# A change to a kernel

A Trainium2 kernel in raw Bass. Each change is traced through the code before it is run; then its result is given, and at the end why.

## The inputs

From the reference program:

~~~python
D_MODEL = 1024
BATCH = 1
SEQ = 512
DEPTH = 2
N_MIXERS = 2
N_RET = (DEPTH + 1) // 2
N_S5 = DEPTH // 2
RET_HEADS = 4
RET_DK = D_MODEL // RET_HEADS
RET_DV = 2 * RET_DK
RET_QK = RET_HEADS * RET_DK
RET_V = RET_HEADS * RET_DV
RET_PROJ = 2 * RET_QK + 2 * RET_V
RET_CHUNK = 128
ROPE_BASE = 10000.0
S5_GROUP = 16
S5_GROUPS = D_MODEL // S5_GROUP
S5_STATE = 64
DT_MIN = 1e-3
DT_MAX = 1e-1
D_FF = 2816
CONV_W = 3
EPS = 1e-6
GRID_W = 64
CTX_LEN = 256
N_FOURIER_GROUPS = 4
FOURIER_GROUP_DIM = D_MODEL // 8
FOURIER_WIDTH = N_FOURIER_GROUPS * FOURIER_GROUP_DIM
N_SGU_HEADS = 4
SGU_HEAD_DIM = D_MODEL // 8
SGU_WIDTH = N_SGU_HEADS * SGU_HEAD_DIM
CHUNK = 128
EVEN_IN_WIDTH = FOURIER_WIDTH + 2 * SGU_WIDTH
EVEN_OUT_WIDTH = FOURIER_WIDTH + SGU_WIDTH
NA_HEADS = 16
NA_HEAD_DIM = D_MODEL // NA_HEADS
WIN_H = 8
WIN_W = 16
N_MOD = 6
NEG_INF = -1e30
N_EVEN = (DEPTH + 1) // 2
N_ODD = DEPTH // 2
_drawn_inputs = setup_inputs
def setup_inputs(seed=0):
    out = dict(first_inputs(seed))
    for name, value in second_inputs(seed + 1).items():
        if name != "x":
            out[name + "_2"] = value
    return out
def setup_inputs(seed=0):
    import zlib
    import numpy as np
    out = dict(_drawn_inputs(seed))
    spreads = {}
    factors = {'s5_lam_re': 8.0,
     's5_c_im': 2.816,
     'ffn_conv_b': 5.138,
     'even_b_s_2': 3.402,
     'odd_q_g_2': 8.0,
     'odd_k_g_2': 8.0,
     'odd_rpb_2': 8.0,
     'ffn_conv_b_2': 8.0}
    for name, (base, spread) in spreads.items():
        noise = np.random.default_rng([zlib.crc32(name.encode()), seed]).standard_normal(out[name].shape)
        drawn = base * np.exp(spread * noise) if base else spread * noise
        out[name] = __import__('jax').numpy.asarray(drawn.astype(out[name].dtype))
    for name, factor in factors.items():
        out[name] = (out[name] * factor).astype(out[name].dtype)
    return out
~~~

## The kernel

This version passes the check below. Parts that the changes do not touch are left out, as marked.

~~~python
import math
from contextlib import ExitStack
import numpy as np
import concourse.bass as bass
from concourse import mybir
F = mybir.dt.float32
R = mybir.dt.float32r
I32 = mybir.dt.int32
ALU = mybir.AluOpType
ACT = mybir.ActivationFunctionType
AX = mybir.AxisListType.X
P = 128
# ... lines 13 to 51 left out
    def up(self, *names):
        self.n += self.step
        for name in names:
            assert self.known or name not in self.at, name
            assert not self.known or self.at[name] == self.n, name
            self.at[name] = self.n
        return self.h, self.step
    def mark(self, name):
        self.at[name] = self.n
    def of(self, name):
        if not self.known:
            return self.h, self.at.get(name, 0)
        return self.h, self.at[name]
# ... lines 65 to 67 left out
    def then_inc(self, h, k):
        return self
# ... lines 70 to 73 left out
    def wait_ge(self, h, v):
        if v > self.waited.get(id(h), 0):
            self.waited[id(h)] = v
            if self.e is not None:
                self.e.wait_ge(h, v)
    def matmul(self, *a, **k):
        return Nothing() if self.e is None else self.e.matmul(*a, **k)
# ... lines 81 to 84 left out
    def tensor_tensor(self, *a, **k):
        return Nothing() if self.e is None else self.e.tensor_tensor(*a, **k)
    def tensor_tensor_reduce(self, *a, **k):
        return Nothing() if self.e is None else self.e.tensor_tensor_reduce(*a, **k)
    def tensor_tensor_scan(self, *a, **k):
        return Nothing() if self.e is None else self.e.tensor_tensor_scan(*a, **k)
# ... lines 91 to 106 left out
def build(nc, d):
    top = ExitStack()
    with top:
# ... lines 110 to 113 left out
        vec, act, pool, pe = (Done(sem(f"{n}_done")) for n in ("vec", "act", "pool", "pe"))
# ... lines 115 to 118 left out
        BK = [top.enter_context(nc.psum_tensor(f"bk{i}", [P, 512], F)) for i in range(4)]
        turns = top.enter_context(nc.psum_tensor("turns", [P, 4, 512], F))
# ... lines 121 to 149 left out
        ssq = at("ssq", 131072, [P, L])
        rs = at("rs", 133120, [P, L])
# ... lines 152 to 160 left out
        Z = 141312
# ... lines 162 to 188 left out
        bank = [None] * 8
        def claim(e, b):
            if bank[b] is not None:
                done, name = bank[b]
                e.wait_ge(*done.of(name))
        AHEAD = [("high", 0), ("high", 1), ("high", 2), ("high", 3)] + [(w, k + 4 * (w == "high")) for k in range(4) for w in ("low", "high")] + \
                [("low", k) for k in range(4, 8)]
        def gemm(e, tag, w0, n_out, nk, xh, xl, xw, t, banks, frees, pair=False, hn=None, after_pair=lambda: None):
# ... lines 197 to 238 left out
            for m in range(m0, n_out):
                bi = banks[m % len(banks)]
# ... lines 241 to 303 left out
        def lo(e, u, sums=True):
            while split.lo <= min(u, len(plan) - 1):
# ... lines 306 to 311 left out
                e.tensor_tensor(wl[i % NH][:, :], raw[i % NR][:, :], wh[i % NH][:, :].bitcast(F), ALU.subtract).then_inc(*vec.up(("lo", i)))
# ... lines 313 to 327 left out
        def mod_step(e):
# ... lines 329 to 349 left out
            if f % 8 == 7:
                part = f // 8
                for ms, c in sets:
# ... lines 353 to 364 left out
                    add.then_inc(*vec.up(("mod", ms, part)))
        def need_mod(e, ms, part):
# ... lines 367 to 369 left out
            e.wait_ge(*vec.of(("mod", ms, part)))
# ... lines 371 to 384 left out
        def token_sums(e, b, src, w, start, stop, c0=0):
# ... lines 386 to 389 left out
        def row_sums(e, b, src, start, stop, c0=0):
# ... lines 391 to 393 left out
        def spread_rows(e, n):
            for g in range(4):
                claim(e, 4 + g)
            e.wait_ge(*vec.of(("rs", n.tag)))
# ... lines 398 to 427 left out
        def norm_add(e, n, j):
            e.wait_ge(*act.of(("sq", n.tag, j)))
            e.wait_ge(*pool.now())
            e.tensor_tensor(n.ssq[:, :n.t], n.ssq[:, :n.t], n.tm[j % 2][:, :n.t], ALU.add).then_inc(*pool.up(("ss", n.tag, j)))
        def busy(e, n, b=7):
            claim(e, b)
            for _ in range(n):
                e.matmul(BK[b][:, 0:128], con("ident"), cst[:, 0:128], start=True, stop=True)
            bank[b] = None
        def norm_sum(e, n, b, between=2, halves=0):
# ... lines 438 to 440 left out
            if n in (n_ce, n_f2, n_cf2, n_o, n_co):
                e.wait_ge(*pool.of(("ss", n.tag, 7)))
                token_sums(e, b, n.ssq[:, :n.t], w, True, True).then_inc(*pe.up(("ms", n.tag)))
# ... lines 444 to 457 left out
        def norm_turn(e, n, b, last=None):
            if n.wide:
                busy(e, 3)
            e.wait_ge(*vec.of(("rs", n.tag)))
# ... lines 462 to 470 left out
        def norm_inverse(e, n):
            e.wait_ge(*act.of(("root", n.tag)))
            e.reciprocal(n.st, n.st).then_inc(*vec.up(("rs", n.tag)))
# ... lines 474 to 495 left out
        def norm_low(e, n, j):
            e.wait_ge(*act.of(("hh", n.tag, j)))
            if n.columns:
                e.tensor_tensor(n.hl[:, j, :], n.pr[j % 2][:, :], n.hh[:, j, :].bitcast(F), ALU.subtract).then_inc(*vec.up(("h", n.tag, j)))
                return
            e.scalar_tensor_tensor(out=n.hl[:, j, :n.t], in0=n.xs[j % len(n.xs)][:, :n.t], scalar=mod(n.ms, n.parts[0], j), in1=n.hh[:, j, :n.t].bitcast(F),
                                   op0=ALU.add, op1=ALU.subtract).then_inc(*vec.up(("h", n.tag, j)))
# ... lines 503 to 535 left out
        def add_to(e, tag, m, b, x, t, ms, part):
            e.wait_ge(*pe.of((tag, m)))
            e.wait_ge(*vec.of(("mod", ms, part)))
            e.scalar_tensor_tensor(out=x[:, m, :t], in0=BK[b][:, :t], scalar=mod(ms, part, m), in1=x[:, m, :t],
                                   op0=ALU.mult, op1=ALU.add).then_inc(*vec.up(("x", tag, m)))
        def add_last(e, tag, b, x, ms, part):
            e.wait_ge(*pe.of((tag, 7)))
            e.wait_ge(*vec.of(("mod", ms, part)))
# ... lines 544 to 547 left out
        def trig_vec(e, tag, th, k, beside=lambda: None):
# ... lines 549 to 551 left out
            e.tensor_scalar(k, k, 12582912.0, None, ALU.subtract).then_inc(*vec.up())
# ... lines 553 to 597 left out
        sh, sl = triangle("Sh", stacked(Z + 53248)), triangle("Sl", stacked(Z + 61440))
# ... lines 599 to 611 left out
        def first_pe(e):
# ... lines 613 to 658 left out
            e.wait_ge(*vec.of(("rs", "r")))
# ... lines 660 to 674 left out
            bank[5] = (act, ("root", "r"))
            bank[6] = (act, ("half", 6))
            bank[7] = (act, ("half", 7))
# ... lines 678 to 710 left out
        def first_vec(e):
# ... lines 712 to 722 left out
            def low(k):
                e.wait_ge(*act.of(("hh", "r", k)))
                e.scalar_tensor_tensor(out=HL[:, k, :], in0=n_r.xs[k % 4][:, :], scalar=mod(0, 0, k), in1=HH[:, k, :].bitcast(F),
                                       op0=ALU.add, op1=ALU.subtract).then_inc(*vec.up(("h", "r", k)))
# ... lines 727 to 735 left out
            e.reciprocal(n_r.st, n_r.st).then_inc(*vec.up(("rs", "r")))
# ... lines 737 to 747 left out
        def ret_pe(e):
# ... lines 749 to 767 left out
            def scores(h):
                e.wait_ge(*vec.of(("ql", h, 3)))
                for mt in range(4):
                    b = 4 + mt % 2
                    n = L - 128 * mt
                    keys, rows = slice(mt * 128, mt * 128 + 128), slice(mt * 128, L)
                    claim(e, b)
# ... lines 775 to 779 left out
                    bank[b] = (vec, ("st", h, mt))
            def values(h):
                for j in range(4):
                    claim(e, GB[j])
                    e.wait_ge(*vec.of(("vl", h, 3)))
                    for mt in range(4):
                        e.wait_ge(*vec.of(("sl", h, mt)))
                        o, w = BK[GB[j]][:, mt * 128:L], slice(j * 128, j * 128 + 128)
# ... lines 788 to 791 left out
                    bank[GB[j]] = (act, ("O", h, j))
            def mean(h):
                claim(e, 4)
                e.wait_ge(*pool.of(("osum", h, 3)))
                e.matmul(BK[4][:, :], con("one512"), ssq[:, :], start=True, stop=True).then_inc(*pe.up(("mean", h)))
                bank[4] = (vec, ("oc", h, 3))
            def var(h):
                claim(e, 5)
                e.wait_ge(*pool.of(("vsum", h, 3)))
                token_sums(e, 5, ssq, con("one512")[:, 0:1], True, True).then_inc(*pe.up(("var", h)))
                bank[5] = (act, ("oroot", h))
            def turned(h):
                e.wait_ge(*vec.of(("ors", h)))
                spread(e, 5, ret_st(h), 4).then_inc(*pe.up(("oturned", h)))
                bank[5] = (vec, ("on", h, 3))
# ... lines 807 to 834 left out
        def ret_act(e):
# ... lines 836 to 886 left out
            def squares(h):
                for j in range(4):
                    e.wait_ge(*vec.of(("oc", h, j)))
                    if j == 0:
                        e.wait_ge(*pe.of(("mean", h)))
                        e.activation(ssq[:, :], r.O[:, 0, :], ACT.Square).then_inc(*act.up(("osq", h, 0)))
# ... lines 893 to 945 left out
        def ret_vec(e):
# ... lines 947 to 953 left out
            def rotate(h, w):
                t1, t2 = BK[2 * w], BK[2 * w + 1]
# ... lines 956 to 961 left out
                e.tensor_tensor(ra[:, :], t1[:, :], r.cos[:, :], ALU.mult).then_inc(*vec.up())
                e.tensor_tensor(rb[:, :], t2[:, :], r.sin[:, :], ALU.mult).then_inc(*vec.up())
                e.wait_ge(*vec.now())
                e.tensor_tensor(r.qk[:, 2 * w, :], ra[:, :], rb[:, :], ALU.subtract).then_inc(*vec.up())
                e.wait_ge(*vec.now())
                e.tensor_tensor(ra[:, :], t1[:, :], r.sin[:, :], ALU.mult).then_inc(*vec.up())
                e.tensor_tensor(rb[:, :], t2[:, :], r.cos[:, :], ALU.mult).then_inc(*vec.up(("rotb", h, w)))
                e.wait_ge(*vec.now())
                e.tensor_tensor(r.qk[:, 2 * w + 1, :], ra[:, :], rb[:, :], ALU.add).then_inc(*vec.up(("rot", h, w)))
            def qk_low(h, i):
                e.wait_ge(*act.of(("qh", h, i)))
                e.tensor_tensor(r.ql[h][:, i, :], r.qk[:, i, :], r.qh[:, i, :].bitcast(F), ALU.subtract).then_inc(*vec.up(("ql", h, i)))
            def v_low(h):
                for tt in range(4):
                    e.wait_ge(*act.of(("vh", h, tt)))
                    e.tensor_tensor(r.vl[:, tt, :], BK[VB[tt]][:, :], r.vh[:, tt, :].bitcast(F), ALU.subtract).then_inc(*vec.up(("vl", h, tt)))
            def s_low(h, mt):
# ... lines 979 to 981 left out
                e.tensor_tensor(r.Sl[h][mt][:, :], (tm + pr)[mt][:, :L - 128 * mt], r.Sh[h][mt][:, :].bitcast(F),
                                ALU.subtract).then_inc(*vec.up(("sl", h, mt)))
# ... lines 984 to 992 left out
            def centred(h):
                e.wait_ge(*pe.of(("mean", h)))
                e.wait_ge(*act.of(("O", h, 3)))
                for j in range(4):
                    e.tensor_tensor(r.O[:, j, :], r.O[:, j, :], BK[4][:, :], ALU.subtract).then_inc(*vec.up(("oc", h, j)))
# ... lines 998 to 1007 left out
            def low(h, j):
                e.wait_ge(*act.of(("oh", h, j)))
                e.tensor_tensor(r.low[h][:, j, :], r.O[:, j, :], r.high[h][:, j, :].bitcast(F), ALU.subtract).then_inc(*vec.up(("ol", h, j)))
# ... lines 1011 to 1070 left out
        def ret_pool(e):
# ... lines 1072 to 1075 left out
            for h in range(4):
                e.wait_ge(*pe.of(("var", h - 1) if h else ("turned", "r")))
                for j in range(1, 4):
                    e.wait_ge(*act.of(("O", h, j)))
                    e.wait_ge(*pool.now())
                    e.tensor_tensor(ssq[:, :], r.O[:, 0, :] if j == 1 else ssq[:, :], r.O[:, j, :], ALU.add).then_inc(*pool.up(("osum", h, j)))
                for j in range(1, 4):
                    e.wait_ge(*act.of(("osq", h, j)))
                    e.wait_ge(*pool.now())
                    e.tensor_tensor(ssq[:, :], ssq[:, :], pr[j % 2][:, :], ALU.add).then_inc(*pool.up(("vsum", h, j)))
# ... lines 1086 to 1095 left out
        def ffn_pe(e, f, beside=lambda e, *key: None, after_pair=lambda: None):
            w0 = W_FFN[f.li]
            for bi, (j0, n) in enumerate(f.blocks):
                for j in range(j0, j0 + n):
                    beside(e, "up", j)
                    b0 = 2 * (j % 2)
                    run(gemm(e, (f.tag, "up", j), w0 + 3 * j0 + 2 * (j - j0), 2, 8, lambda k: f.hn.hh[:, k, :f.t], lambda k: f.hn.hl[:, k, :f.t],
                             h_of(f.hn), f.t, [b0, b0 + 1],
                             lambda m: (vec, ("pr", f.tag, j)) if m else (vec, ("conv", f.tag, j)), pair=(j == 0), hn=f.hn if f.hn.wide else None, after_pair=after_pair))
                for m in gemm(e, (f.tag, "dn", bi), w0 + 3 * j0 + 2 * n, 8, n, lambda k: f.gh[:, k, :], lambda k: f.gl[:, k, :],
                              lambda e, k: e.wait_ge(*vec.of(("gl", f.tag, j0 + k))), f.t, [0, 1, 2, 3],
                              lambda m: (vec, ("x", (f.tag, "dn", bi), m))):
                    beside(e, "dn", bi, m)
            end(pe, f.tag)
        def ffn_act(e, f, beside=lambda e, *key: None):
            for bi, (j0, n) in enumerate(f.blocks):
                for j in range(j0, j0 + n):
# ... lines 1113 to 1127 left out
                    if bi:
                        e.wait_ge(*pe.of(((f.tag, "dn", bi - 1), 7)))
# ... lines 1130 to 1132 left out
                for m in range(8):
                    hi(e, last_unit((f.tag, "dn", bi), m, n) + 2)
                    if m == 2 and f.nxt in (n_s5, n_fin) and bi == len(f.blocks) - 1:
                        preload(e)
                    if m == 7 and f.nxt is n_s5 and bi == len(f.blocks) - 1:
                        last_square(e, n_s5, (f.tag, "dn", bi))
                    elif f.nxt is n_fin and bi == len(f.blocks) - 1:
# ... lines 1140 to 1143 left out
                    elif f.nxt is not None and bi == len(f.blocks) - 1:
                        if f.t == LC and m:
                            norm_square(e, f.nxt, m - 1, vec, ("x", (f.tag, "dn", bi), m - 1))
                        if f.t == L or m == 7:
                            norm_square(e, f.nxt, m, vec, ("x", (f.tag, "dn", bi), m))
                    beside(e, "dn", bi, m)
            end(act, f.tag)
        def ffn_vec(e, f, beside=lambda e, *key: None):
            t = f.t
            for bi, (j0, n) in enumerate(f.blocks):
                for j in range(j0, j0 + n):
# ... lines 1155 to 1177 left out
                    e.tensor_tensor(f.gl[:, j - j0, :], p[:, :t], f.gh[:, j - j0, :].bitcast(F), ALU.subtract).then_inc(*vec.up(("gl", f.tag, j)))
# ... lines 1179 to 1182 left out
                for m in range(8):
                    lo(e, last_unit((f.tag, "dn", bi), m, n) + 2, False)
                    if m == 7 and bi == len(f.blocks) - 1 and f.nxt in (n_s5, n_fin):
                        add_last(e, (f.tag, "dn", bi), 3, f.x, f.ms, 5)
                    else:
                        add_to(e, (f.tag, "dn", bi), m, m % 4, f.x, t, f.ms, 5)
                    beside(e, "dn", bi, m)
# ... lines 1190 to 1209 left out
        s.C = at("C", T0, [P, 32, 64])
        s.S = at("S", T0 + 8192, [P, 32, 64])
        s.a0 = at("a0", T0 + 16896, [P, 32, 64])
# ... lines 1213 to 1216 left out
        def tables_vec(e, part):
# ... lines 1218 to 1230 left out
            if part == 0:
# ... lines 1232 to 1236 left out
            def powers(n):
# ... lines 1238 to 1243 left out
                tt(s.PW[:, 0, 1 + n:1 + 2 * n, :], u0, u1, ALU.subtract)
# ... lines 1245 to 1247 left out
            def double(co, si, c, s_):
# ... lines 1249 to 1251 left out
                tt(co, z(7), z(8), ALU.subtract)
# ... lines 1253 to 1256 left out
            if part == 1:
# ... lines 1258 to 1264 left out
            if part == 2:
                powers(2)
                powers(4)
            if part == 3:
                ts(s.PW[:, 2:4, :, :], s.PW[:, 0:2, :, :], -1.0, None, ALU.mult, None)
                vec.mark("s5pw")
                ts(z(11), ar, 1.0, None, ALU.subtract, None)
# ... lines 1272 to 1275 left out
            if part == 4:
# ... lines 1277 to 1282 left out
                tt(z(16), z(16), z(17), ALU.subtract)
                tt(z(16), z(16), z(12), ALU.mult)
                vec.mark("s5coef")
            if part == 5:
                double(z(18), z(19), z(6), z(5))
                double(z(10), z(11), z(18), z(19))
            if part == 6:
                double(s.tz[:, 0, 0, :], s.tz[:, 1, 0, :], z(10), z(11))
                turn(0)
            if part == 7:
                turn(1)
                turn(2)
            if part == 8:
# ... lines 1296 to 1298 left out
        def tables_act(e, part):
            z = s.z
            if part == 0:
# ... lines 1302 to 1304 left out
            if part == 1:
# ... lines 1306 to 1309 left out
        def piece_pe(e, bt):
            q0 = 4 * bt
            for ri in range(2):
                claim(e, 6 + ri)
                e.wait_ge(*pool.of(("ET", bt)))
                for q in range(4):
                    mm = e.transpose(BK[6 + ri][:, q * 128:q * 128 + 128], s.ET[:, ri, q, :, :].rearrange("p s i -> p (s i)"), con("ident"))
                mm.then_inc(*pe.up(("Et", bt, ri)))
                bank[6 + ri] = (act, ("Et", bt, ri))
            for hf in range(2):
                claim(e, 4 + hf)
            e.wait_ge(*pool.of(("CA", bt)))
            flat = s.bc[:, :, :, :].rearrange("p r t i -> p (r t i)")
            for ri in range(2):
                for q in range(4):
                    for hf in range(2):
                        rows = slice(64 * hf, 64 * hf + 64)
                        c = ri * 512 + (q0 + q) * 16
                        mm = e.matmul(BK[4 + hf][32 * q:32 * q + 32, 0:128], flat[rows, c:c + 32],
                                      s.CA[rows, ri, q, 0:8, :].rearrange("p k i -> p (k i)"), start=(ri == 0), stop=(ri == 1))
                        if q == 3 and ri == 1:
                            mm.then_inc(*pe.up(("Kt", bt, hf)))
            for hf in range(2):
                bank[4 + hf] = (vec, ("skip", bt, hf))
        def piece_act(e, bt):
            for ri in range(2):
                e.wait_ge(*pe.of(("Et", bt, ri)))
                if bt:
                    e.wait_ge(*d_e[ri].of(("e", bt - 1, ri)))
                e.activation(s.stg[:, ri, :], BK[6 + ri][:, :], ACT.Copy).then_inc(*act.up(("Et", bt, ri)))
                e.wait_ge(*act.now())
                e.dma_start(E_d[bt, :, ri * 512:ri * 512 + 512], s.stg[:, ri, :]).then_inc(*d_e[ri].up(("e", bt, ri)))
# ... lines 1342 to 1356 left out
        def tables_pool(e):
# ... lines 1358 to 1368 left out
            br, bi = s.bc[:, 0, :, :], s.bc[:, 1, :, :]
            u0, u1 = (s.stg[:, q, :].rearrange("p (a b) -> p a b", b=16) for q in range(2))
            tt(u0, bi, fi, ALU.mult)
            tt(u1, br, fi, ALU.mult)
            tt(br, br, fr, ALU.mult)
            tt(bi, bi, fr, ALU.mult)
            tt(br, br, u0, ALU.subtract)
            tt(bi, bi, u1, ALU.add, "s5bb")
            def chain(a0, a1, p, nk, rr, ii, b0, *names):
                t_ = s.tp[:, :, 0:nk, :]
                tt(a0, p[0], rr, ALU.mult)
                tt(t_, p[1], ii, ALU.mult)
                tt(a0, a0, t_, ALU.subtract)
                tt(a1, p[b0], ii, ALU.mult)
                tt(t_, p[b0 + 1], rr, ALU.mult)
# ... lines 1384 to 1405 left out
            for ri in range(2):
                e.wait_ge(*d_e[ri].of(("e", 7, ri)))
            e.wait_ge(*pool.now())
            e.memset(s.C[:, :, 0:1], 1.0).then_inc(*pool.up())
            e.memset(s.S[:, :, 0:1], 0.0).then_inc(*pool.up())
            for q in range(6):
# ... lines 1412 to 1414 left out
                C0, S0, C1, S1, t_ = s.C[:, :, 0:n], s.S[:, :, 0:n], s.C[:, :, n:2 * n], s.S[:, :, n:2 * n], s.tt[:, :, 0:n]
                tt(C1, C0, c, ALU.mult)
                tt(t_, S0, si, ALU.mult)
                tt(C1, C1, t_, ALU.subtract)
# ... lines 1419 to 1423 left out
            e.tensor_copy(s.a0[:, :, :], s.z(0).unsqueeze(2).to_broadcast([P, 32, 64])).then_inc(*pool.up())
            e.wait_ge(*pool.now())
            e.memset(s.a0[:, :, 0:1], 0.0).then_inc(*pool.up("s5turns"))
        s.Ux = at("Ux", Z, [P, 64, 64])
        s.EB = [at(f"EB{i}", Z + (16384 + 4096 * i if i < 4 else 66048), [P, 1024]) for i in range(5)]
        s.EB += [at(f"EB{5 + i}", 16384 + 4096 * i, [P, 1024]) for i in range(4)]
        s.wr = at("wr", CS, [P, 512])
        s.wi = at("wi", CS + 2048, [P, 512])
        s.zr = [at(f"zr{i}", Z + 57856 + 2048 * i, [P, 8, 64]) for i in range(2)]
        s.zi = [at(f"zi{i}", Z + 61952 + 2048 * i, [P, 8, 64]) for i in range(2)]
# ... lines 1434 to 1440 left out
        LOADS = [("E", 0), ("E", 1), ("M", 0), ("M", 1), ("E", 2), ("E", 3), ("M", 2), ("M", 3), ("E", 4), ("E", 5), ("F", 0), ("F", 1), ("F", 2),
                 ("E", 6), ("E", 7), ("M", 4), ("M", 5), ("F", 3), ("M", 6), ("M", 7), ("F", 4), ("F", 5), ("F", 6), ("F", 7)]
        PLACES = [0, 1, 2, 3, 4, 0, 1, 2, 3, 4, 0, 1, 2, 7, 8, 5, 6, 3, 4, 0, 1, 2, 7, 8]
        SLOT = dict(zip(LOADS, PLACES))
# ... lines 1445 to 1449 left out
        def y_banks(qr):
            return (2, 3) if qr % 2 == 0 else (6, 7)
        def first_three(e):
            u0 = open_units(("glu", 0), W_GLU, 2)
            open_units(("glu", 1), W_GLU + 2, 2)
            def product(w, k, last):
                u, b, c = u0 + w, BK[w][:, :], slice(k * 128, k * 128 + 128)
# ... lines 1457 to 1461 left out
            def ready(w):
                claim(e, w)
# ... lines 1464 to 1477 left out
                product(2, k, k == 7)
            claim(e, 3)
            e.wait_ge(*act.of(("hi", u0 + 3)))
            e.wait_ge(*vec.of(("lo", u0 + 3)))
            for k in range(8):
                product(3, k, k == 7)
            for w in range(4):
                bank[w] = (vec, ("glu", w // 2)) if w % 2 else (act, ("sig", w // 2))
        def s5_pe(e):
            norm_sum(e, n_s5, 5)
            norm_turn(e, n_s5, 5)
            g = gemm(e, "s5u", W_S5, 8, 8, lambda k: HH[:, k, :], lambda k: HL[:, k, :], h_of(n_s5), L, U_BANKS, lambda m: (act, ("u", m)), pair=True, hn=n_s5)
            def past(qr):
                for ri in range(2):
                    claim(e, 4 + ri)
                for bt in (2 * qr, 2 * qr + 1):
                    sl = SLOT["E", bt]
                    e.wait_ge(*d_eb[sl].of(("E", bt)))
                    e.wait_ge(*d_ux[bt].of(("ux", bt)))
                    for ri in range(2):
                        for q in range(4):
                            for hf in range(2):
                                c0 = ri * 512 + q * 128 + 64 * hf
                                o = (4 * (bt % 2) + q) * 64
                                mm = e.matmul(BK[4 + ri][64 * hf:64 * hf + 64, o:o + 64], s.EB[sl][:, c0:c0 + 64],
                                              s.Ux[:, 2 * (4 * bt + q) + hf, :], start=True, stop=True)
                    mm.then_inc(*pe.up(("E", bt)))
                for ri in range(2):
                    bank[4 + ri] = (vec, ("in", qr))
            def own(qr):
                for b in y_banks(qr):
                    claim(e, b)
                for i, bt in enumerate((2 * qr, 2 * qr + 1)):
                    sl = SLOT["M", bt]
                    e.wait_ge(*d_eb[sl].of(("M", bt)))
                    for gg in range(8):
                        o = (4 * i + gg // 2) * 64
                        for hf in range(2):
                            c0 = gg * 128 + 64 * hf
                            mm = e.matmul(BK[y_banks(qr)[gg % 2]][64 * hf:64 * hf + 64, o:o + 64], s.EB[sl][:, c0:c0 + 64],
                                          s.Ux[:, 8 * bt + gg, :], start=(i == 0 and gg < 2), stop=False)
                    mm.then_inc(*pe.up(("M", bt)))
            def out(qr):
# ... lines 1521 to 1527 stand in the diff
                                rows = slice(64 * hf, 64 * hf + 64)
                                o = (4 * i + q) * 64
                                mm = e.matmul(BK[y_banks(qr)[hf]][:, o + 1:o + 64], s.EB[sl][rows, (4 * ri + q) * 128:(4 * ri + q) * 128 + 128],
                                              zz[qr % 2][rows, 4 * i + q, 0:63], start=False, stop=(i == 1 and q == 3 and ri == 1))
                                if q == 3 and ri == 1:
                                    mm.then_inc(*pe.up(("F", bt, hf), *([("F", bt)] if hf else [])))
                for hf in range(2):
                    bank[y_banks(qr)[hf]] = (act, ("y", qr, hf))
            for _ in range(2):
                next(g)
            past(0)
            own(0)
            for _ in range(2):
                next(g)
            past(1)
            own(1)
            run(g)
# ... lines 1545 to 1555 stand in the diff
                b0 = 2 * (m % 2)
                run(gemm(e, ("glu", m), W_GLU + 2 * m, 2, 8, lambda k: HH[:, k, :], lambda k: HL[:, k, :],
                         lambda e, k: e.wait_ge(*vec.of(("yl", k))), L, [b0, b0 + 1],
                         lambda w: (vec, ("glu", m)) if w else (act, ("sig", m))))
            end(pe, "s5")
        def s5_act(e):
            norm_act(e, n_s5, 5)
            def u(m):
                hi(e, last_unit("s5u", m, 8) + 2)
                e.wait_ge(*pe.of(("s5u", m)))
                if m >= 4:
                    e.wait_ge(*d_u[m - 4].of(("u", m - 4)))
                else:
                    e.wait_ge(*vec.of(("h", "s5", 7)))
                e.activation(s.uS[m % 4][:, :].rearrange("p (s c) -> p c s", s=8), BK[U_BANKS[m]][:, :].rearrange("p (c s) -> p c s", s=8),
# ... lines 1571 to 1573 left out
            def y(qr):
                for hf in range(2):
                    e.wait_ge(*pe.of(("F", 2 * qr + 1)))
                    e.wait_ge(*pe.of(("s5u", 7)))
                    e.activation(s.Yx[:, 16 * qr + hf:16 * qr + 16:2, :], BK[y_banks(qr)[hf]][:, :].rearrange("p (g c) -> p g c", c=64),
                                 ACT.Copy).then_inc(*act.up(("y", qr, hf)))
                e.wait_ge(*act.now())
                e.dma_start(Y_d[2 * qr:2 * qr + 2].rearrange("m p x -> p m x"),
                            s.Yx[:, 16 * qr:16 * qr + 16, :].rearrange("p (m g) c -> p m (g c)", m=2)).then_inc(*d_y[qr].up(("y", qr)))
# ... lines 1583 to 1596 left out
            for qr in range(4):
                y(qr)
                if 0 < qr < 3:
                    gelu(2 * qr - 2)
                    gelu(2 * qr - 1)
            for m in range(4, 8):
                gelu(m)
            for m in range(8):
                hi(e, base["glu", m] + 2)
                e.wait_ge(*pe.of((("glu", m), 0)))
                e.wait_ge(*vec.of(("x", "glu", m - 2)) if m >= 2 else vec.of(("yl", 7)))
                e.activation(pr[m % 2][:, :], BK[2 * (m % 2)][:, :], ACT.Sigmoid).then_inc(*act.up(("sig", m)))
                hi(e, base["glu", m] + 3)
                if m == 7:
                    preload(e)
                    last_square(e, n_f1, "glu")
                    continue
                norm_square(e, n_f1, m, vec, ("x", "glu", m))
# ... lines 1615 to 1660 stand in the diff
                e.wait_ge(*act.of(("yh", m)))
                e.wait_ge(*d_y[m // 2].of(("y", m // 2)))
                e.tensor_tensor(HL[:, m, :], s.uS[m % 4][:, :], HH[:, m, :].bitcast(F), ALU.subtract).then_inc(*vec.up(("yl", m)))
            for m in range(8):
                lo(e, base["glu", m] + 3)
                g, b = pr[m % 2], 2 * (m % 2) + 1
                e.wait_ge(*pe.of((("glu", m), 1)))
                e.wait_ge(*act.of(("sig", m)))
                e.wait_ge(*vec.of(("mod", 1, 2)))
                if m == 7:
                    by_chunk = lambda a: a[:, :].rearrange("p (s h c) -> p h s c", s=8, h=2)
                    for hf in range(2):
                        e.scalar_tensor_tensor(out=by_chunk(g)[:, hf], in0=by_chunk(BK[b])[:, hf], scalar=mod(1, 2, m), in1=by_chunk(g)[:, hf],
                                               op0=ALU.mult, op1=ALU.mult).then_inc(*vec.up(*([("glu", m)] if hf else [])))
# ... lines 1675 to 1683 left out
        def s5_pool(e):
# ... lines 1685 to 1691 left out
            for n, (kind, bt) in enumerate(LOADS):
                sl = SLOT[kind, bt]
                for m in {5: range(4), 10: (4, 5), 17: (6,), 20: (7,)}.get(n, ()):
                    fetch(m)
                if sl > 4 and HELD[kind, bt] is None:
# ... lines 1697 to 1699 left out
                if kind == "E":
                    for ri in range(2):
                        e.wait_ge(*d_e[ri].of(("e", 7, ri)))
# ... lines 1703 to 1709 left out
                e.dma_start(s.EB[sl][:, :], src).then_inc(*d_eb[sl].up((kind, bt)))
# ... lines 1711 to 1718 left out
        sqg = rs
        n_e.st = rs[:, 0:128]
        n_fin.st = ssq[:, 0:128]
        def twin_square(e, j):
# ... lines 1723 to 1731 left out
            for hf in range(2):
                e.wait_ge(*vec.of(("x", x, 7, hf)))
                t = slice(256 * hf, 256 * hf + 256)
# ... lines 1735 to 1741 left out
        def context_in(e):
            for m in range(4):
                if m % 3 == 0:
                    u0 = open_units(("ce", "in", m // 3), W_EVEN + m, 3 if m == 0 else 1)
                u, bi = u0 + m % 3, (2, 2, 3, 0)[m]
                b = BK[bi][:, 256 * (m % 2):256 * (m % 2) + 256]
                if m != 1:
                    claim(e, bi)
# ... lines 1750 to 1758 left out
                bank[bi] = (act, ("fu", "ce", m))
# ... lines 1760 to 1766 left out
        def twin_pe(e, inputs):
            next(inputs)
            claim(e, 1)
            e.wait_ge(*pool.of(("ss", "fin", 5)))
            row_sums(e, 1, ssq, True, False)
# ... lines 1772 to 1781 left out
            bank[1] = (act, ("root", "fin"))
# ... lines 1783 to 1785 left out
            for g in range(4):
                bank[4 + g] = (vec, ("xs", "e", 7))
        def fin_turn(e):
            spread_rows(e, n_fin)
            for g in range(4):
                bank[4 + g] = (vec, ("x", "fin", 7))
# ... lines 1792 to 1850 left out
        def even(tag, x, t, ms, hn, nxt, c_banks, l_banks, g_banks, u_banks):
# ... lines 1852 to 1862 left out
            v.S = at(f"S{tag}", Z + (16384 if t == L else 34816), [P, 4, v.half])
            v.D = at(f"D{tag}", Z + (20480 if t == L else 36864), [P, 4, v.half])
            v.E = at(f"E{tag}", Z + 24576, [P, 4, 128])
            v.Y = (ssq, rs)
# ... lines 1867 to 1869 left out
        def even_pe(e, v, after_pair, early=lambda e, m: None, between=lambda: None, out_pair=lambda: None):
# ... lines 1871 to 1875 left out
            def over_c(g):
                b = v.c_banks[g]
                claim(e, b)
                e.wait_ge(*vec.of(("fold", tag, g)))
                e.wait_ge(*d_ev.of("even"))
                for j in range(nh):
                    c = j * 256
                    e.matmul(BK[b][:, c:c + 128], v.S[:, g, j * 128:j * 128 + 128], dc[:, 0:128], start=True, stop=True)
                    mm = e.matmul(BK[b][:, c + 128:c + 256], v.D[:, g, j * 128:j * 128 + 128], dc[:, 128:256], start=True, stop=(j > 0))
                    if j == 0:
                        mm = e.matmul(BK[b][:, 128:256], v.E[:, g, :], dc[:, 0:128], start=False, stop=True)
                mm.then_inc(*pe.up(("ac", tag, g)))
                bank[b] = (act, ("ac", tag, g))
            def over_l(g):
                b = v.l_banks[g]
                claim(e, b)
# ... lines 1892 to 1900 left out
                bank[b] = (vec, ("yl", tag, g))
            def gate(g):
                b = v.g_banks[g]
                claim(e, b)
# ... lines 1905 to 1912 left out
                bank[b] = (vec, ("gp", tag, g))
# ... lines 1914 to 2024 left out
        def fold(e, v, g):
# ... lines 2026 to 2028 left out
            if g == 0:
                e.memset(v.E[:, :, :], 0.0).then_inc(*vec.up())
                e.memset(v.D[:, :, 0:1], 0.0).then_inc(*vec.up())
            e.tensor_tensor(v.S[:, g, 1:half], f[:, 1:half], f[:, t - 1:half:-1], ALU.add).then_inc(*vec.up())
            e.tensor_tensor(v.D[:, g, 1:half], f[:, 1:half], f[:, t - 1:half:-1], ALU.subtract).then_inc(*vec.up())
            e.tensor_copy(v.S[:, g, 0:1], f[:, 0:1]).then_inc(*vec.up())
            if g == 0:
                e.wait_ge(*vec.now())
            e.tensor_copy(v.E[:, g, 0:1], f[:, half:half + 1]).then_inc(*vec.up(("fold", tag, g)))
        def even_vec(e, v, early=lambda e, m: None, beside=lambda e, m: None):
# ... lines 2039 to 2045 left out
            def unfold(g):
# ... lines 2047 to 2055 left out
                e.tensor_tensor(y[:, t - 1:half:-1], BK[b][:, 1:half], y[:, 1:half], ALU.subtract).then_inc(*vec.up())
# ... lines 2057 to 2064 left out
            def low(k, src):
                e.wait_ge(*act.of(("mh", tag, k)))
                e.tensor_tensor(hn.hl[:, k, :t], src[:, :t], hn.hh[:, k, :t].bitcast(F), ALU.subtract).then_inc(*vec.up(("ml", tag, k)))
# ... lines 2068 to 2182 left out
        def odd_pe(e):
            def turned(group, q):
                before = BEFORE.get(group)
                for tt in TURNS.get(group, {}).get(q, ()):
                    b = 4 + tt % 2
                    claim(e, b)
# ... lines 2189 to 2192 left out
                    bank[b] = (act, ("qk", before, tt))
# ... lines 2194 to 2204 left out
            def scores(s_):
                p, qb = s_ // 4, s_ % 4
                k0 = KEYS_AT[qb]
                for hf in range(2):
                    claim(e, S_BANK(s_, hf))
                e.wait_ge(*act.of(("qk", ("k", 1), 3)))
                for part in range(2):
                    for hf in range(2):
                        rows = slice(64 * hf, 64 * hf + 64)
                        b = S_BANK(s_, hf)
                        keys = o.Kc[rows, p, :] if part else o.K[rows, p, k0:k0 + 256]
                        mm = e.matmul(BK[b][:, 256 * part:256 * part + 256], o.Q[rows, p, 128 * qb:128 * qb + 128], keys, start=True, stop=True)
                        if part:
                            mm.then_inc(*pe.up(("qks", s_, hf)))
                            bank[b] = (vec, ("mx", s_, hf))
# ... lines 2220 to 2233 left out
            def turns(s_):
                claim(e, 4)
                claim(e, 5)
# ... lines 2237 to 2244 left out
                bank[4], bank[5] = (act, ("pt", s_)), (vec, ("pt", s_))
            def values(s_):
                p, qb = s_ // 4, s_ % 4
                hb, b = p // 4, 6 + p % 2
                if qb == 0:
                    claim(e, b)
# ... lines 2251 to 2269 left out
                bank[b] = (vec, ("od", p))
            def divisors(p):
                b = 6 + (p + 1) % 2
                claim(e, b)
# ... lines 2274 to 2276 left out
                tr.then_inc(*pe.up(("rs", "odd", p)))
                bank[b] = (act, ("rs", "odd", p))
# ... lines 2279 to 2292 left out
        def odd_act(e):
# ... lines 2294 to 2301 left out
            def units(group, beside=None):
                for q in range(4):
# ... lines 2304 to 2307 left out
                    if q == 0 and group in BEFORE:
                        before = BEFORE[group]
                        e.wait_ge(*vec.of(("qs", before, TILES[before[0]] - 1)))
                        e.activation(root_of(before), root_of(before), ACT.Sqrt, bias=con("eps"), scale=1.0 / 64).then_inc(*act.up(("qr", before)))
# ... lines 2312 to 2352 left out
            for i in range(1, NS + 4):
                if i >= 5 and i % 4 == 1:
                    p = (i - 5) // 4
                    e.wait_ge(*pe.of(("rs", "odd", p)))
                    e.activation(o.Rt[:, :], BK[6 + (p + 1) % 2][:, :], ACT.Copy).then_inc(*act.up(("rs", "odd", p)))
# ... lines 2358 to 2366 left out
                if i >= 4 and i % 4 == 0:
                    p = i // 4 - 1
                    e.wait_ge(*vec.of(("rs", "odd", p)))
# ... lines 2370 to 2373 left out
                if 2 <= i < NS:
                    if i % 4 == 0 and i >= 8:
                        e.wait_ge(*vec.of(("rs", "odd", i // 4 - 2)))
# ... lines 2377 to 2386 left out
        def odd_vec(e):
# ... lines 2388 to 2401 left out
            def units(group, beside=None):
                for q in range(4):
# ... lines 2404 to 2408 left out
                    if q == 0 and group in BEFORE:
                        before = BEFORE[group]
                        roots = root_of(before)
                        e.wait_ge(*act.of(("qr", before)))
# ... lines 2413 to 2442 left out
            for i in range(1, NS + 4):
                if 2 <= i < NS:
                    largest(i, 0)
                if i >= 4 and i % 4 == 0:
# ... lines 2447 to 2449 left out
                    e.reciprocal(sums, sums).then_inc(*vec.up(("rs", "odd", p)))
# ... lines 2451 to 2457 left out
                if i >= 6 and i % 4 == 2:
                    p = (i - 6) // 4
                    e.wait_ge(*pe.of(("pv", 4 * p + 3)))
                    e.wait_ge(*act.of(("rs", "odd", p)))
                    e.tensor_tensor(o.Rt[:, :], BK[6 + p % 2][:, :], o.Rt[:, :], ALU.mult).then_inc(*vec.up(("od", p)))
                if i >= 7 and i % 4 == 3:
                    p = (i - 7) // 4
                    e.wait_ge(*act.of(("oh", p)))
                    e.tensor_tensor(natural(HL[:, p, :]), blocks(o.Rt[:, :]), natural(HH[:, p, :].bitcast(F)), ALU.subtract).then_inc(*vec.up(("ol", p)))
# ... lines 2467 to 2514 left out
        def bias(e, h):
# ... lines 2516 to 2521 left out
            for v in range(3):
                e.tensor_tensor(o.BM[:, 3 * (h % 4) + v, :], mk[:, 256 * v:256 * v + 256], o.Bh[h % 2][:, BIAS_AT[v]:BIAS_AT[v] + 256],
                                ALU.subtract).then_inc(*pool.up(*([("bm", h)] if v == 2 else [])))
# ... lines 2525 to 2805 left out
def _const():
# ... lines 2807 to 2829 left out
    cols = []
# ... lines 2831 to 2882 left out
~~~

## The check

Each version is built for the chip and then run in the instruction-level simulator with its race detector on. The run must end, and the outputs must be finite and agree with the reference within bounds. A version can fail by a data race, a semaphore race, a deadlock, NaN or inf, wrong values, a read of memory that it has not written, or a refusal by the build. The simulator fills memory that was never written with NaN and refuses most reads of bytes that still belong to an earlier tile.

## Change 1, to the kernel above

~~~diff
--- before.py
+++ after.py
@@ -1521,7 +1521,7 @@
                 for i, bt in enumerate((2 * qr, 2 * qr + 1)):
                     sl = SLOT["F", bt]
                     e.wait_ge(*d_eb[sl].of(("F", bt)))
-                    e.wait_ge(*vec.of(("z", qr)))
+                    e.wait_ge(*vec.of(("z", bt)))
                     for q in range(4):
                         for ri, zz in ((0, s.zr), (1, s.zi)):
                             for hf in range(2):
@@ -1545,11 +1545,11 @@
             past(2)
             out(0)
             out(1)
+            past(3)
             own(2)
-            past(3)
             own(3)
             out(2)
-            busy(e, 16, 0)
+            busy(e, 6, 0)
             out(3)
             first_three(e)
             for m in range(2, 8):
@@ -1615,46 +1615,48 @@
             end(act, "s5")
         def s5_vec(e):
             norm_vec(e, n_s5)
-            def scan(qr):
-                t8 = slice(8 * qr, 8 * qr + 8)
-                C, S = s.C[:, t8, :], s.S[:, t8, :]
-                a0 = s.a0[:, t8, :].rearrange("p t c -> p (t c)")
+            def scan(qr, i=0, n=8):
+                t0 = n * i
+                tn, cols = slice(8 * qr + t0, 8 * qr + t0 + n), slice(64 * t0, 64 * t0 + 64 * n)
+                C, S = s.C[:, tn, :], s.S[:, tn, :]
+                a0 = s.a0[:, tn, :].rearrange("p t c -> p (t c)")
                 v3 = lambda a: a.rearrange("p (t c) -> p t c", c=64)
-                br, bi = v3(BK[4][:, :]), v3(BK[5][:, :])
-                t1, t2, wr, wi = ssq, rs, s.wr, s.wi
+                br, bi = v3(BK[4][:, cols]), v3(BK[5][:, cols])
+                t1, t2, wr, wi = ssq[:, cols], rs[:, cols], s.wr[:, cols], s.wi[:, cols]
+                zr, zi = s.zr[qr % 2][:, t0:t0 + n, :], s.zi[qr % 2][:, t0:t0 + n, :]
                 e.wait_ge(*pool.of("s5turns"))
-                e.wait_ge(*pe.of(("E", 2 * qr + 1)))
+                e.wait_ge(*pe.of(("E", 2 * qr + (t0 + n) // 4 - 1)))
                 e.wait_ge(*vec.now())
-                e.tensor_tensor(v3(t1[:, :]), br, C, ALU.mult).then_inc(*vec.up())
-                e.tensor_tensor(v3(t2[:, :]), bi, S, ALU.mult).then_inc(*vec.up())
+                e.tensor_tensor(v3(t1), br, C, ALU.mult).then_inc(*vec.up())
+                e.tensor_tensor(v3(t2), bi, S, ALU.mult).then_inc(*vec.up())
                 e.wait_ge(*vec.now())
-                e.tensor_tensor(wr[:, :], t1[:, :], t2[:, :], ALU.add).then_inc(*vec.up())
+                e.tensor_tensor(wr, t1, t2, ALU.add).then_inc(*vec.up())
                 e.wait_ge(*vec.now())
-                e.tensor_tensor(v3(t1[:, :]), bi, C, ALU.mult).then_inc(*vec.up())
-                e.tensor_tensor(v3(t2[:, :]), br, S, ALU.mult).then_inc(*vec.up(("in", qr)))
-                e.tensor_tensor_scan(wr[:, :], a0, wr[:, :], 0.0, ALU.mult, ALU.add).then_inc(*vec.up())
-                e.wait_ge(*vec.of(("in", qr)))
-                e.tensor_tensor(wi[:, :], t1[:, :], t2[:, :], ALU.subtract).then_inc(*vec.up())
+                e.tensor_tensor(v3(t1), bi, C, ALU.mult).then_inc(*vec.up())
+                e.tensor_tensor(v3(t2), br, S, ALU.mult).then_inc(*vec.up(("part", qr, i), *([("in", qr)] if t0 + n == 8 else [])))
+                e.tensor_tensor_scan(wr, a0, wr, 0.0, ALU.mult, ALU.add).then_inc(*vec.up())
+                e.wait_ge(*vec.of(("part", qr, i)))
+                e.tensor_tensor(wi, t1, t2, ALU.subtract).then_inc(*vec.up())
                 e.wait_ge(*vec.now())
-                e.tensor_tensor_scan(wi[:, :], a0, wi[:, :], 0.0, ALU.mult, ALU.add).then_inc(*vec.up())
-                zr, zi = s.zr[qr % 2], s.zi[qr % 2]
+                e.tensor_tensor_scan(wi, a0, wi, 0.0, ALU.mult, ALU.add).then_inc(*vec.up())
                 if qr >= 2:
                     e.wait_ge(*pe.of(("F", 2 * qr - 3)))
                 e.wait_ge(*vec.now())
-                e.tensor_tensor(v3(t1[:, :]), v3(wi[:, :]), S, ALU.mult).then_inc(*vec.up())
-                e.tensor_tensor(zr[:, :, :], v3(wr[:, :]), C, ALU.mult).then_inc(*vec.up())
-                e.tensor_tensor(v3(t2[:, :]), v3(wr[:, :]), S, ALU.mult).then_inc(*vec.up())
-                e.tensor_tensor(zi[:, :, :], v3(wi[:, :]), C, ALU.mult).then_inc(*vec.up())
+                e.tensor_tensor(v3(t1), v3(wi), S, ALU.mult).then_inc(*vec.up())
+                e.tensor_tensor(zr, v3(wr), C, ALU.mult).then_inc(*vec.up())
+                e.tensor_tensor(v3(t2), v3(wr), S, ALU.mult).then_inc(*vec.up())
+                e.tensor_tensor(zi, v3(wi), C, ALU.mult).then_inc(*vec.up())
                 e.wait_ge(*vec.now())
-                e.tensor_tensor(zr[:, :, :], zr[:, :, :], v3(t1[:, :]), ALU.subtract).then_inc(*vec.up())
-                e.tensor_tensor(zi[:, :, :], zi[:, :, :], v3(t2[:, :]), ALU.add).then_inc(*vec.up(("z", qr)))
+                e.tensor_tensor(zr, zr, v3(t1), ALU.subtract).then_inc(*vec.up())
+                e.tensor_tensor(zi, zi, v3(t2), ALU.add).then_inc(*vec.up(*[("z", 2 * qr + t0 // 4 + q) for q in range(n // 4)]))
             lo(e, base["s5u"] + 3 + 3)
             scan(0)
             lo(e, base["s5u"] + 5 + 3)
             scan(1)
             lo(e, base["s5u"] + 6 + 3)
             scan(2)
-            scan(3)
+            scan(3, 0, 4)
+            scan(3, 1, 4)
             lo(e, base["s5u"] + 7 + 3)
             need_mod(e, 1, 2)
             for m in range(8):
~~~

### Trace

1. Hunks in order.
 - `out(qr)`: the wait `("z", qr)` becomes `("z", bt)`. It guards reads of `s.zr`/`s.zi`.
 - `s5_pe`: `past(3)` (banks 4, 5; slots of E6, E7) moves ahead of `own(2)` (banks 2, 3; slots of M4, M5). `busy(e, 16, 0)` becomes 6 matmuls into bank 0.
 - `scan` gains `i=0, n=8` and works on column slices of `ssq`, `rs`, `s.wr`, `s.wi`, `s.zr`, `s.zi` and banks 4 and 5. It waits on a computed `("E", ...)`, adds the name `("part", qr, i)`, and names z marks per `bt`.
 - Calls: `scan(3)` becomes `scan(3, 0, 4)` then `scan(3, 1, 4)`.

2. Names of z. With `n=8`, `t0=0`, the list `2 * qr + t0 // 4 + q` for q in 0, 1 gives z0, z1 for qr=0, z2, z3 for qr=1 and z4, z5 for qr=2. `scan(3,0,4)` gives z6. `scan(3,1,4)` has `t0=4` and gives z7. `out(3)` at i=0, bt=6 reads `zz[1][rows, 0..3, 0:63]`, which is what the first half writes (`t0:t0+n` = 0:4). At i=1, bt=7 reads 4..7, written by the second half. Every name exists once, and each producer is matched. A further user of `("z", ...)` in left-out lines cannot be judged.

3. Sliced arithmetic. For `scan(3,1,4)`, `tn` is 28:32, `cols` is 256:512, and `v3` gives 4 tiles of 64. Does the scan started at 0.0 in the middle break the recurrence? The pool code sets `e.memset(s.a0[:, :, 0:1], 0.0)`, so each 64-column tile restarts by itself. The split gives the same values. Shapes agree: zr is [P, 4, 64], C is [P, 4, 64]. Each operation has at most the same SBUF and PSUM operands as before; the products that read banks 4 and 5 take one PSUM input and one SBUF input, as VectorE allows.

4. Temporaries between halves. The first half uses columns 0:256 of `ssq`, `rs`, `wr`, `wi`; the second uses 256:512. `e.wait_ge(*vec.now())` at the head also waits for the previous half. Within a half, the second pair of products overwrites t1, t2 after `vec.now()` has covered the add into wr, and `wi` waits on `("part", qr, i)`, the increment of the later product. Vector completions therefore cover both inputs. The scan of wr needs the earlier add; the `vec.now()` before the products covers it. This closes.

5. Reuse of zr. `scan(3, *)` writes `s.zr[1]`, read by `out(1)`. It waits `pe.of(("F", 3))`, incremented by `out(1)` before `past(3)` begins. `scan(2)` waits F1, from `out(0)`. Both are issued on PE before the moved block, so no cycle forms there.

6. Does moving `past(3)` deadlock against loads? By `LOADS`/`PLACES`, E6 is load 13 in slot 7 and E7 is load 14 in slot 8, both ahead of M4 and M5 (15, 16). The `fetch` calls come at n=17 for m=6 and n=20 for m=7. After load 14 and before n=20 the reused slots are: load 17 (F3, slot 3, after E4), load 18 (M6, slot 4, after E5) and load 19 (M7, slot 0, after F0). E4 and E5 are from `past(2)` and F0 from `out(0)`, all before `past(3)`. Nothing there needs M4 or M5. The waits in lines 1697 to 1709 are left out, so only this holder order can be checked. F6 and F7 take slots 7 and 8 after E6 and E7, now earlier. No cycle is visible.

7. Claims on banks. `past(3)` claims 4 and 5 on `("in", 2)`. In `scan(2)` that mark is on the last product reading PSUM, ahead of its F1 wait, and it now has `t0 + n == 8`. `own(2)` claims 2 and 3 on `("y", 0, hf)`, which needs F1 and `("s5u", 7)`, both issued earlier. `own(3)` claims 6 and 7 on `("y", 1, hf)`, needing F3. `("in", 3)` is marked only by `scan(3,1,4)`, so the next claimer of banks 4 and 5 waits for both halves. This closes.

8. The halves against PE writes. `past(3)` runs `for bt in (6, 7)` and places `mm.then_inc(*pe.up(("E", bt)))` after each bt. For bt=6, `o = (4 * 0 + q) * 64` covers columns 0:256 of banks 4 and 5. For bt=7, `o` covers 256:512 of the same two banks, on partitions 0:64 and 64:128.
 `scan(3, 0, 4)` waits `("E", 2 * 3 + 4 // 4 - 1)` = `("E", 6)`. It then reads `BK[4][:, 0:256]` and `BK[5][:, 0:256]` on all 128 partitions.
 Could something else order those reads with the E7 matmuls? The PE side of bt=7 waits only on `d_eb[8]` and `d_ux[7]`, with no Vector value past `("in", 2)`. On the Vector side, `s5turns`, E6 and `vec.now()` precede the reads. The F3 wait comes after them and names a count older than `past(3)`. The E7 wait appears only in `scan(3,1,4)`. So nothing orders the E7 writes with the first half's four reads.

9. Are disjoint columns enough? The bytes do not overlap. The Trainium skill's PSUM page states that a TensorE write and a VectorE read in one bank × quadrant at the same time raise `PSUM_COLLISION`, even at disjoint columns, and that the guard must be by bank × quadrant. Here all four quadrants coincide in both banks. In the old code `scan(3)` waited for E7, so every matmul into the banks was complete before the first read.

10. Is the overlap likely in time? Vector still has the tail of `scan(2)` after `("in", 2)`: two scans, a subtract, four products and two combines, over 512 columns. PE needs 16 small matmuls per bt. If E7 and its Ux part are already loaded, PE may finish first. But `fetch(7)` sits at n=20, later than `fetch(6)` at n=17, with loads 17 to 19 between, so the E7 matmuls can lag. The timing may hide the meeting; no semaphore forbids it. A detector that works by ordering at bank level reports it in any case.

11. `busy(e, 6, 0)`: claims bank 0, writes columns 0:128, then sets `bank[0] = None`; only the count drops. `first_three` issues on PE behind it, and TensorE matmuls complete in order. `out(3)` is guarded by `("z", 6)`, `("z", 7)` and the F loads, not by this filler. This closes.

12. Weighing. Arithmetic, names, slots and deadlock hold in the printed lines. The one fault is step 8: the E7 matmuls into banks 4 and 5 are unordered with the first half-scan's reads of the same banks. The forecast is a PSUM bank conflict, reported as a data race. The remaining doubt is whether the detector counts disjoint columns of one bank, or only accesses that actually meet in time.

Verdict before the run: it fails with a data race (chance of passing: 36 in 100).

### Result

The version failed with a data race.

~~~text
PsumBankConflict: PSUM bank conflict (core 0): DVE READ(turns) and the earlier PE WRITE(turns) both use PSUM bank 4, partitions 0-31, and nothing orders them: the earlier instruction is PE instruction #4253 and engine DVE is only synchronized with PE instructions through #4246.
Prior Instruction I-4913 :  PE Matmult out=[dt.float32@turns_set+448:[[2048, 64], [1, 64]]] in=[dt.float32@Ux_143_set+3968:[[4096, 128], [1, 64]], dt.float32@EB8_152_set+384:[[1024, 128], [1, 64]]] start_tensor_calc=True stop_tensor_calc=True tile_size=(128, 64) tile_position=(0, 0) 
Current Instruction I-17598 : DVE TensorTensor wait:S[vec_done_1]>=757 out=[dt.float32@ssq_84_set:[[512, 128], [1, 256]]] in=[dt.float32@turns_set:[[2048, 128], [1, 256]], dt.float32@C_139_set+1536:[[2048, 128], [1, 256]]] op=AluOpType.mult  update:S[vec_done_1]++1
~~~

## Trying a fix

Step 8 found this. #4253 is the seventh E7 matmul: `Ux` offset 3968 is tile 62 (`bt` 7, `q` 3, `hf` 0), and `turns` offset 448 lies in bank 4. DVE knows PE only through #4246, the E6 mark; `C` offset 1536 is tile 24, `scan(3, 0, 4)`. The computed `("E", ...)` wait must again cover E7.

~~~diff
--- before.py
+++ after.py
@@ -1626,5 +1626,5 @@
                 zr, zi = s.zr[qr % 2][:, t0:t0 + n, :], s.zi[qr % 2][:, t0:t0 + n, :]
                 e.wait_ge(*pool.of("s5turns"))
-                e.wait_ge(*pe.of(("E", 2 * qr + (t0 + n) // 4 - 1)))
+                e.wait_ge(*pe.of(("E", 2 * qr + 1)))
                 e.wait_ge(*vec.now())
                 e.tensor_tensor(v3(t1), br, C, ALU.mult).then_inc(*vec.up())
~~~

Both halves now read banks 4 and 5 only after E7, the last matmul of `past(3)`. The halves, the per-`bt` z marks, the moved `past(3)` and the short `busy` stay, so `out(3)` can still take z6 before z7. E7 needs no value of `scan(3)`, so the wait closes no cycle. The next claim still waits for the second half's `("in", 3)`. A left-out user of the renamed z marks remains the main risk, and looks unlikely. Chance of passing: 88 in 100.

The patched version passed the check.

The patched version passed the check, which bears out that the missing order on E7 was the fault; it was not run on a chip. The patch cures it: both halves read banks 4 and 5 after E7. It gives up the first half's start on E6 alone, while z6 still comes before z7. The forecast's view of left-out users of the z marks was a guess. The moved `past(3)` and the shorter `busy` passed with the rest and were not tested alone.

## Why change 1 failed

The deciding rule is the one that the message applies and the Trainium skill's PSUM page states: guard by bank × quadrant, since a TensorE write and a VectorE read collide even at disjoint columns. Before the change, `scan(3)` waited for E7, so the last write into either bank was complete before the first read. On a chip the harm comes when the two meet in time; the failed version was not run on one.

The trace in hindsight. The forecast was right. Step 8 decided it, and step 9 supplied the bank × quadrant rule. The result settles the doubt left in steps 10 and 12: the checker reports missing order within one bank although the columns, 448:512 against 0:256, are disjoint. Steps 2 and 6 leaned on left-out lines, for other users of the z marks and for the slot-holder waits, and said so. The message does not touch either, and the patched version, which keeps both, passed.

To carry over. When a consumer of a PSUM bank is split so that its first part waits for only some of the matmuls, check that the remaining matmuls write a different bank (or other quadrants) or are otherwise ordered with its accesses, because disjoint columns do not keep TensorE and VectorE apart.
